# A change to a kernel

A Trainium2 kernel in raw Bass. Each change is traced through the code before it is run; then its result is given, and at the end why.

## The inputs

From the reference program:

~~~python
D_MODEL = 1024
BATCH = 1
SEQ = 512
DEPTH = 2
GRID_W = 64
CTX_LEN = 256
N_MIXERS = 2
N_ATTN_LAYERS = (DEPTH + N_MIXERS - 1) // N_MIXERS
N_RET_LAYERS = DEPTH // N_MIXERS
HEAD_DIM = 64
N_HEADS = D_MODEL // HEAD_DIM
N_KV_HEADS = N_HEADS // 4
GQA_GROUP = N_HEADS // N_KV_HEADS
WINDOW = 128
ATTN_BLOCK = 128
ATTN_PROJ = (N_HEADS + 2 * N_KV_HEADS) * HEAD_DIM
RET_HEADS = D_MODEL // 256
RET_QK_DIM = D_MODEL // RET_HEADS
RET_V_DIM = 2 * D_MODEL // RET_HEADS
RET_VWIDTH = 2 * D_MODEL
RET_CHUNK = 128
RET_PROJ = 2 * D_MODEL + 2 * RET_VWIDTH
D_FF = -(-8 * D_MODEL // (3 * 256)) * 256
ROPE_BASE = 10000.0
EPS = 1e-6
NEG_INF = -1e30
HY_WIDTH = D_MODEL // 4
HY_GROUPS = 4
ATT_WIDTH = D_MODEL // 2
ATT_HEADS = 4
ATT_HEAD_DIM = ATT_WIDTH // (2 * ATT_HEADS)
POOL_WINDOWS = (2, 4, 8, 16)
POOL_WIDTH = D_MODEL - HY_WIDTH - ATT_WIDTH
POOL_GROUP = POOL_WIDTH // len(POOL_WINDOWS)
IN_WIDTH = 3 * HY_WIDTH + 3 * ATT_WIDTH + POOL_WIDTH
ROPE_THETA = 500000.0
def setup_inputs(seed=0):
    out = dict(first_inputs(seed))
    for name, value in second_inputs(seed + 1).items():
        if name != "x":
            out[name + "_2"] = value
    return out
def setup_inputs(seed=0):
    import zlib
    import numpy as np
    out = dict(_drawn_inputs(seed))
    spreads = {}
    factors = {'norm1_g': 4.291,
     'norm2_g': 4.164,
     'attn_q_norm': 8.0,
     'attn_k_norm': 8.0,
     'attn_sink': 8.0,
     'ret_gn_g': 6.874,
     'hy_conv_b_2': 3.981,
     'hy_fb1_2': 5.807,
     'hy_freq1_2': 5.002,
     'hy_fb2_2': 4.341,
     'hy_freq2_2': 5.056,
     'att_lq1_2': 8.0,
     'att_lk1_2': 4.78,
     'att_lk2_2': 9.41,
     'att_subln_g_2': 3.531,
     'pool_b_2': 7.455,
     'pool_scale_2': 3.926,
     'moe_bgc_2': 5.582,
     'moe_bgf_2': 28.236,
     'ple_bg_2': 27.55,
     'att_lq2_2': 3.278}
    for name, (base, spread) in spreads.items():
        noise = np.random.default_rng([zlib.crc32(name.encode()), seed]).standard_normal(out[name].shape)
        drawn = base * np.exp(spread * noise) if base else spread * noise
        out[name] = jnp.asarray(drawn.astype(out[name].dtype))
    for name, factor in factors.items():
        out[name] = (out[name] * factor).astype(out[name].dtype)
    return out
~~~

## The kernel

This version passes the check below. Parts that the changes do not touch are left out, as marked.

~~~python
import itertools
import math
from contextlib import ExitStack
import numpy as np
import concourse.bass as bass
from concourse import mybir
from concourse.alu_op_type import AluOpType as ALU
F32 = mybir.dt.float32
F32R = mybir.dt.float32r
ACT = mybir.ActivationFunctionType
AX = mybir.AxisListType
P = 128
D = 1024
S = 512
# ... lines 15 to 64 left out
    def then_inc(self, sem, by):
        return self
# ... lines 67 to 69 left out
        self.e, self.met, self.at = e, {}, ()
    def wait_ge(self, sem, value):
        if self.met.get(sem.name, 0) < value:
            self.met[sem.name] = value
            if self.e is not None:
                self.e.wait_ge(sem, value)
    def matmul(self, o, w, x, first, last):
        return NOTHING if self.e is None else self.e.matmul(o, w, x, start=first, stop=last)
# ... lines 78 to 83 left out
    def tensor_tensor(self, *a):
        return NOTHING if self.e is None else self.e.tensor_tensor(*a)
# ... lines 86 to 104 left out
        return NOTHING if self.e is None else self.e.dma_start(o, i, cond=used)
# ... lines 106 to 117 left out
        return 0 if self.e is None else self.e.value_load(x, min_val=low, max_val=high)
# ... lines 119 to 123 left out
    def done(self, *events, by=1):
        self.n += by
        for event in events:
            self.table[event] = self.n
        return self.sem, by
    def mark(self, event):
        self.table[event] = self.n
    def at(self, event):
        return self.sem, self.value(event)
    def value(self, event):
        return self.table[event] if self.sure else self.table.get(event, 0)
    def now(self):
        return self.sem, self.n
class Ring:
    def __init__(self, aps):
        self.aps, self.n, self.place, self.back, self.before = aps, 0, {}, {}, ()
# ... lines 140 to 154 left out
def build(nc, io, out):
    ctx = ExitStack()
    with ctx:
# ... lines 158 to 174 left out
        BFR = nc.alloc_sbuf_tensor_at("BFR", [P, NB], F32R, offset=bf_at)
# ... lines 176 to 206 left out
        pe_done, act_done, dve_done, pool_done = (signal("s_" + n) for n in ("pe", "act", "dve", "pool"))
# ... lines 208 to 296 left out
        def lo_upto(pool, event, last=len(UNITS)):
            while W.next_low < len(UNITS):
# ... lines 299 to 307 left out
                pool.tensor_tensor(lo, W.raw_aps[W.raw[u]], hi.bitcast(F32), ALU.subtract).then_inc(*pool_done.done(("lo", u)))
# ... lines 309 to 351 left out
        def pe_project_pair(pe, keys, parts, ready):
            outs = [[take_bank(pe, key + (j,), n) for j, _, n in parts] for key in keys]
            assert W.b == UB
            us = []
            for i, k in itertools.product(range(len(parts)), range(8)):
                j = parts[i][0]
                for z, key in enumerate(keys):
# ... lines 359 to 455 left out
        def dve_norm_lo(dve, s, k, j, n, B):
# ... lines 457 to 459 left out
            dve.scalar_tensor_tensor(HS[j].lo[:, k, :], h, B[:, k:k + 1], HS[j].hf[:, k, :], ALU.add, ALU.subtract).then_inc(
# ... lines 461 to 469 left out
        def pool_norm(pool, s, k, j, n):
# ... lines 471 to 474 left out
            pool.tensor_tensor(HS[j].lo[:, k, :], h, HS[j].hf[:, k, :], ALU.subtract).then_inc(
# ... lines 476 to 689 left out
        KHH, KLL = (BFR[:, a:a + 3072].rearrange("p (g t) -> p g t", g=4) for a in (1280, 4352))
        KHF = BFR[:, 1280:4352].bitcast(F32).rearrange("p (g t) -> p g t", g=4)
# ... lines 692 to 711 left out
                c = 768 * int(role == "rr")
                v = BF[:, 9728 + c:10496 + c] if i in (1, 3) else flat[:, 1536 + c:2304 + c]
            return v[:, 0:S] if j == 0 else v[:, S:T_ALL]
        def hn_before(i):
            return {0: None, 1: None, 2: 0, 3: 1, 4: 2}.get(i, i - 1)
        def fin(i):
            if i in (2, 3):
                return BF[:, 9728 + 768 * i:10496 + 768 * i]
            return flat[:, 768 * (i % 2):768 * (i % 2) + 768]
        def pe_head(pe, key, outs=None):
            if outs is None:
                outs = [take_bank(pe, key + (j,), n) for j, _, n in XP]
            pe_project_to(pe, outs, key, 8, XP, h_pair, h_ready("att"))
        def pe_project_to(pe, outs, key, kt, parts, x, ready, ks=None):
            for k in ks or range(kt):
                w = next_block(pe)
                for j, _, n in parts:
                    for count in ready(k, j):
                        pe.wait_ge(*count)
                for o, (j, _, n) in zip(outs, parts):
                    hi, lo = x(k, j)
                    pe.matmul(o, w[0], hi, k == 0, False)
                    pe.matmul(o, w[0], lo, False, False)
                for i, (o, (j, _, n)) in enumerate(zip(outs, parts)):
                    hi, lo = x(k, j)
                    events = [key + (j,)] if k == kt - 1 else []
                    events += left() if i == len(parts) - 1 else []
                    t = pe.matmul(o, w[1], hi, False, k == kt - 1)
                    if events:
                        t.then_inc(*pe_done.done(*events))
        def head_bank(key, j):
            n = (S, L)[j]
            return bank.of(key + (j,))[:, 0:n] if HEADS.index(key) < 4 else PS[:, 6 + j, 0:n]
        def mean_bank(key, j):
            n = (S, L)[j]
            if HEADS.index(key) < 4:
                return bank.of(("hm", key, j))[:, 0:n]
            return PS[:, 7, L:S] if j else PS[:, 5, :]
        def pe_head_mean(pe, key):
            i = HEADS.index(key)
            for j, _, n in XP:
                if i < 4:
                    take_bank(pe, ("hm", key, j), n)
                else:
                    if i > 4:
                        pe.wait_ge(*act_done.at(("hrr", HEADS[i - 1], j)))
                    if j:
                        pe.wait_ge(*dve_done.at(("hq1", key, 1)))
                    if i == 4 and j == 0:
                        pe.wait_ge(*dve_done.at(("ada", 3)))
                    if i >= 6 and j == 0:
                        pe.wait_ge(*dve_done.at(("x", "att", i // 2 - 3, 1, 6)))
                pe.wait_ge(*act_done.at(("hsq", key, j)))
                pe.matmul(mean_bank(key, j), BD64[:, :], hn(i, "sq", j), True, True).then_inc(*pe_done.done(("hm", key, j)))
        def act_head(act, key):
            i = HEADS.index(key)
            for j, _, n in XP:
                hi_upto(act, key + (j,))
                act.wait_ge(*pe_done.at(key + (j,)))
                if hn_before(i) is not None:
                    act.wait_ge(*(pool_done if j == 0 else dve_done).at(("head", HEADS[hn_before(i)], j)))
                act.activation(hn(i, "sq", j), head_bank(key, j), ACT.Square).then_inc(*act_done.done(("hsq", key, j)))
        def act_head_root(act, key):
            i = HEADS.index(key)
            for j, _, n in XP:
                act.wait_ge(*pe_done.at(("hm", key, j)))
                act.activation(hn(i, "rr", j), mean_bank(key, j), ACT.Sqrt, bias=EPS6).then_inc(*act_done.done(("hrr", key, j)))
                if i < 4:
                    bank.give(("hm", key, j), act_done.now())
        def act_keys(act, m):
            f = fin(m)
            act.wait_ge(*pool_done.at(("head", ("k", m), 0)))
            act.wait_ge(*dve_done.at(("head", ("k", m), 1)))
            act.activation(KHH[0:64, 2 * m, :], f[0:64, :], ACT.Copy).then_inc(*act_done.done())
# ... lines 786 to 801 stand in the diff
            act.wait_ge(*dve_done.at(("head", ("q", 2 * g + m), 1)))
            if g:
                act.wait_ge(*pe_done.at(("st", g - 1, len(TILES) - 1)))
            act.activation(QS[0:64, m, :], fin(i)[0:64, :], ACT.Copy).then_inc(*act_done.done())
            act.activation(QS[64:128, 2 + m, :], fin(i)[64:128, :], ACT.Copy).then_inc(*act_done.done(("queries", g, m)))
        def pool_queries(pool, g, m):
            f = fin(2 + 2 * g + m)
            pool.wait_ge(*act_done.at(("queries", g, m)))
            pool.wait_ge(*pool_done.now())
            pool.tensor_tensor(QS[64:128, m, :], f[0:64, :], QF[0:64, m, :], ALU.subtract).then_inc(*pool_done.done())
            pool.wait_ge(*pool_done.now())
            pool.tensor_tensor(QS[0:64, 2 + m, :], f[64:128, :], QF[64:128, 2 + m, :], ALU.subtract).then_inc(
                *pool_done.done(("queries", g, m)))
            pool.wait_ge(*pool_done.now())
        def dve_head(dve, key):
            i = HEADS.index(key)
            for j, _, n in XP:
                dve.wait_ge(*pe_done.at(key + (j,)))
# ... lines 820 to 826 stand in the diff
                                  ).then_inc(*dve_done.done(("hq1", key, j)))
                if i < 4:
                    bank.give(key + (j,), dve_done.now())
        def dve_head_root(dve, key):
            i = HEADS.index(key)
            for j, _, n in XP:
                rr, q1 = hn(i, "rr", j), hn(i, "q1", j)
                dve.wait_ge(*act_done.at(("hrr", key, j)))
                dve.reciprocal(rr, rr).then_inc(*dve_done.done())
                dve.wait_ge(*dve_done.now())
                dve.tensor_tensor(q1, q1, rr, ALU.mult).then_inc(*dve_done.done(("head", key, j) if j else ("hqr", key)))
                if j == 0:
                    dve.wait_ge(*dve_done.now())
                    dve.stream_shuffle(hn(i, "sq", j), q1, SW16).then_inc(*dve_done.done(("hsw", key)))
        def pool_head(pool, key):
            i = HEADS.index(key)
            q1, sq = hn(i, "q1", 0), hn(i, "sq", 0)
            pool.wait_ge(*const_in["c_a"].at("c_l0"))
            pool.wait_ge(*dve_done.at(("hsw", key)))
            pool.tensor_tensor(q1, q1, COS, ALU.mult).then_inc(*pool_done.done())
            pool.tensor_tensor(sq, sq, SIN, ALU.mult).then_inc(*pool_done.done())
            pool.wait_ge(*pool_done.now())
            pool.tensor_tensor(q1, q1, sq, ALU.add).then_inc(*pool_done.done(("head", key, 0)))
        def span(blk):
            lo, hi = (max(blk - 1, 0), min(blk + 2, 4)) if blk < 4 else (0, 0)
            return lo, hi, (hi - lo) * P
        def key_tiles(blk):
            lo, hi, nl = span(blk)
            return [4, 5] + list(range(lo, hi))
        def masked(blk, kt):
            return None if blk >= 4 or kt >= 4 or kt == blk else int(kt > blk)
        TILES = [(blk, jt) for blk in range(6) for jt in range(len(key_tiles(blk)))]
        LAST = {blk: max(t for t, (b, jt) in enumerate(TILES) if b == blk) for blk in range(6)}
        def place_of(hh):
            return hh // 2 + 2 * (hh % 2)
        def pe_max(pe, g, it):
            blk, hh = it // 4, it % 4
            lo, hi, nl = span(blk)
            o, r = 1024 * (it % 2), 64 * (hh % 2)
            pe.wait_ge(*act_done.at(("queries", g, hh // 2)))
            pe.wait_ge(*act_done.at(("keys", g // 2)))
            pe.wait_ge(*act_done.at("masks"))
            if it >= 2:
                pe.wait_ge(*dve_done.at(("mx", g, it - 2)))
            elif g:
                pe.wait_ge(*act_done.at(("exp", g - 1, len(TILES) - 1)))
                if it:
                    pe.wait_ge(*dve_done.at(("sv", g - 1, 4)))
            w = QS[r:r + 64, place_of(hh), blk * P:blk * P + P]
            k = KHH[r:r + 64, g, :]
            t = pe.matmul(PSF[:, o + 256:o + 512], w, k[:, S:T_ALL], True, True)
            if nl:
                t = pe.matmul(PSF[:, o + 512:o + 512 + nl], w, k[:, lo * P:hi * P], True, False)
                edges = [kt for kt in range(lo, hi) if masked(blk, kt) is not None]
                for kt in edges:
                    c = o + 512 + (kt - lo) * P
                    t = pe.matmul(PSF[:, c:c + P], IDR[:, :], MSR[:, masked(blk, kt), :], False, kt == edges[-1])
            t.then_inc(*pe_done.done(("ms", g, it)))
        def pe_scores(pe, g, t):
            blk, jt = TILES[t]
            kt, o = key_tiles(blk)[jt], PS[:, t % 3, :]
# ... lines 888 to 894 stand in the diff
                pe.wait_ge(*act_done.at(("exp", g, t - 3)))
            pe.matmul(o, ONER, DG[blk % 2], True, False)
            if masked(blk, kt) is not None:
                pe.matmul(o, MSR[:, masked(blk, kt), :], IDR[:, :].unsqueeze(1).to_broadcast([P, 4, P]), False, False)
            pe.matmul(o, KHH[:, g, c:c + P], QS[:, :, q:q + P], False, False)
            pe.matmul(o, KLL[:, g, c:c + P], QS[:, :, q:q + P], False, True).then_inc(*pe_done.done(("st", g, t)))
        def pe_values(pe, g, t):
            blk, jt = TILES[t]
            kt, acc = key_tiles(blk)[jt], PS[:, 3 + blk % 2, :]
            a = 192 * (g // 2) + 64 * (g % 2)
            pe.wait_ge(*act_done.at(("exp", g, t)))
            pe.wait_ge(*act_done.at(("v", kt)))
            if jt == 0 and blk >= 2:
                pe.wait_ge(*dve_done.at(("sv", g, blk - 2)))
            elif jt == 0 and blk == 1 and g:
                pe.wait_ge(*dve_done.at(("x", "att", g - 1, 0, OUT_EARLY[g - 1] - 2)))
            pe.matmul(acc, VD[:, kt, a:a + P], PTB[t % 4], jt == 0, False).then_inc(*pe_done.done(("pv", g, t)))
            if t == LAST[blk]:
                pe.wait_ge(*pool_done.at(("esd", g, blk)))
                pe.matmul(acc, SIDE[:, 64 * (g % 2):64 * (g % 2) + P], ESD[(6 * g + blk) % 2], False, True).then_inc(
                    *pe_done.done(("acc", g, blk)))
        def pe_att(pe):
            pe_head(pe, ("k", 0))
            pe_head(pe, ("k", 1))
            pe_head_mean(pe, ("k", 0))
            pe_head(pe, ("q", 0))
            pe_head_mean(pe, ("k", 1))
            pe_head(pe, ("q", 1))
            pe_head_mean(pe, ("q", 0))
            us = [next_unit(pe), next_unit(pe)]
            for tl in range(6):
                pe_tokens(pe, ("vt", tl), tl, us)
                if tl == 0:
                    pe_head_mean(pe, ("q", 1))
            pe_done.mark(("unit", W.u - 1))
            pe_done.mark(("unit", W.u))
            for n in range(bank.n - 8, bank.n):
                for count in bank.back.get(n, ()):
                    pe.wait_ge(*count)
            bank.n += 4
            for g in range(4):
                if 0 < g < 3:
                    pe_next_head(pe, g, 0, range(0, 4))
                for it in range(24):
                    pe_max(pe, g, it)
                    if 0 < g < 3 and it == 0:
                        pe_next_head(pe, g, 0, range(4, 8))
                    if (g, it) in ADA_AT:
                        pe_ada_pair(pe, ADA_AT[g, it])
                    if (g, it) in ADA_TURN_AT:
                        pe_ada_turn(pe, ADA_TURN_AT[g, it])
                    if g == 0 and 4 <= it < 20 and it % 2:
                        pe_next_head(pe, 0, 0, range(it // 2 - 2, it // 2 - 1))
                    if g and it >= 5 and it % 2 and (it - 5) // 2 < OUT_EARLY[g - 1]:
                        pe_att_out(pe, g - 1, (it - 5) // 2)
                for t in range(len(TILES) + 2):
                    if t < len(TILES):
                        pe_scores(pe, g, t)
                    if t >= 2:
                        pe_values(pe, g, t - 2)
                    if g < 3 and t == 2:
                        pe_head_mean(pe, ("q", 2 * g + 2))
                    if g < 3 and t == 8:
                        pe_next_head(pe, g, 1, range(8))
                    if g < 3 and t == 11:
                        pe_head_mean(pe, ("q", 2 * g + 3))
                if g == 2:
                    pe_done.mark("heads")
            for g, m in OUT_LATE:
                pe_att_out(pe, g, m)
            pe_done.mark(("h used", "att"))
        ADA_AT = {**{(0, 2 * n): 16 + 2 * n for n in range(4)}, **{(0, 10 + 2 * n): 24 + 2 * n for n in range(4)},
                  **{(3, n): 32 + 2 * n for n in range(4)}, **{(3, 12 + n): 40 + 2 * n for n in range(4)}}
        ADA_ROW_AT = {(0, 2): 2, (0, 4): 3, (3, 1): 4, (3, 4): 5}
        ADA_TURN_AT = {(0, 9): 2, (0, 20): 3, (3, 5): 4, (3, 18): 5}
        ADA_TURNED_AT = {(0, 10): 2, (0, 21): 3, (3, 6): 4, (3, 19): 5}
        def pe_ada_pair(pe, m):
            if m == 24:
                pe.wait_ge(*act_done.at(("ada", 2)))
            elif m == 32:
                for j in range(2):
                    pe.wait_ge(*dve_done.at(("hq1", ("q", 7), j)))
                pe.wait_ge(*act_done.at(("hrr", ("q", 7), 1)))
            elif m == 40:
                for j in range(2):
                    pe.wait_ge(*dve_done.at(("x", "att", 2, j, 2)))
            pe_ada_tile(pe, m)
            pe_ada_tile(pe, m + 1)
        def pe_next_head(pe, g, m, ks):
            key = ("q", 2 * g + 2 + m)
            if ks[0] == 0 and (g or m):
                for j in range(2):
                    pe.wait_ge(*dve_done.at(("hq1", ("q", 2 * g + 1 + m), j)))
                    if m and g:
                        pe.wait_ge(*dve_done.at(("x", "att", g - 1, j, 7)))
                pe.wait_ge(*act_done.at(("hrr", ("q", 2 * g + 1 + m), 1)))
            pe_project_to(pe, [PS[:, 6, :], PS[:, 7, 0:L]], key, 8, XP, h_pair, h_ready("att"), ks)
        OUT_EARLY = (8, 8, 4)
        OUT_LATE = [(2, m) for m in range(4, 8)] + [(3, m) for m in range(8)]
        def out_banks(g, m):
            if (g, m) in OUT_LATE:
                return ((6, 7), (0, 1), (2, 5))[OUT_LATE.index((g, m)) % 3]
            return ((4, 5), (6, 7))[m % 2]
        def pe_att_out(pe, g, m):
            a, b = out_banks(g, m)
            if (g, m) in OUT_LATE:
                n = OUT_LATE.index((g, m))
                if n == 2:
                    pe.wait_ge(*dve_done.at(("ada", 5)))
                if n < 3:
                    pe.wait_ge(*act_done.at(("exp", 3, len(TILES) - 1)))
                for j in range(2):
                    pe.wait_ge(*dve_done.at(("x", "att", *((2, j, 3) if n < 3 else (OUT_LATE[n - 3][0], j, OUT_LATE[n - 3][1])))))
            elif m == 0:
                pe.wait_ge(*dve_done.at(("sv", g, 5)))
                pe.wait_ge(*act_done.at(("hrr", ("q", 2 * g + 3), 0)))
            elif m == 1:
                if g == 2:
                    pe.wait_ge(*dve_done.at(("ada", 4)))
                for j in range(2):
                    pe.wait_ge(*dve_done.at(("hq1", ("q", 2 * g + (4 if g < 2 else 3)), j)))
                pe.wait_ge(*act_done.at(("hrr", ("q", 2 * g + 3), 1)))
            else:
                for j in range(2):
                    pe.wait_ge(*dve_done.at(("x", "att", g, j, m - 2)))
            pe_project_to(pe, [PS[:, a, :], PS[:, b, 0:L]], ("att", "out", g, m), 2, XP, lambda k, j: OP[g][j].pair(k),
                          lambda k, j: [pool_done.at(("o", g, b)) for b in (range(4) if j == 0 else (4, 5))])
            if m == 7:
                pe_done.mark(("o used", g))
        def act_att(act):
            act.wait_ge(*const_in["c_a"].at("c_l0"))
            act.activation(MSR, MSK, ACT.Copy).then_inc(*act_done.done())
            act.wait_ge(*dve_done.at("sides"))
            act.activation(ONER, SM[:, 960:1088], ACT.Copy).then_inc(*act_done.done("masks"))
            def values(tl):
                hi_upto(act, ("vt", tl), UNITS.index(("att", 7)))
                act.wait_ge(*pe_done.at(("vt", tl)))
                act.activation(VD[:, tl, :].rearrange("p (a c d) -> p a c d", a=2, c=3)[:, :, 0:3:2, :],
                               bank.of(("vt", tl))[:, 0:256].rearrange("p (a c d) -> p a c d", a=2, c=2), ACT.Copy
                               ).then_inc(*act_done.done(("v", tl)))
                bank.give(("vt", tl), act_done.now())
            act_head(act, ("k", 0))
            act_head(act, ("k", 1))
            act_head_root(act, ("k", 0))
# ... lines 1039 to 1049 stand in the diff
            values(3)
            values(4)
            values(5)
            act_queries(act, 0, 1)
            for g in range(4):
                if 0 < g < 3:
                    act_head(act, ("q", 2 * g + 2))
                for blk in range(6):
                    if (g, blk) in ADA_ROW_AT:
                        act_ada_row(act, ADA_ROW_AT[g, blk])
                    act_sink(act, g, blk)
                    if g and blk == 3:
                        hi_upto(act, ("att", "out", g - 1, 3, 1))
                if 0 < g < 3:
                    hi_upto(act, ("att", "out", g - 1, 7, 1))
                if g == 0:
                    act_head(act, ("q", 2))
                for t in range(len(TILES) + 6):
                    if t < len(TILES):
                        act_exp(act, g, t)
                    if g < 3 and t == 2:
                        hi_upto(act, ("q", 2 * g + 2, 1))
                    if g < 3 and t == 4:
                        act_head_root(act, ("q", 2 * g + 2))
                    if g < 3 and t == 9:
                        act_head(act, ("q", 2 * g + 3))
                    if g < 3 and t == 11:
                        hi_upto(act, ("q", 2 * g + 3, 1))
                    if g < 3 and t == 13:
                        act_head_root(act, ("q", 2 * g + 3))
                    if g < 3 and t == len(TILES):
                        act_queries(act, g + 1, 0)
                        act_queries(act, g + 1, 1)
                    for blk in range(6):
                        if t - 3 == LAST[blk]:
                            act_sums(act, g, blk)
                        if t - 5 == LAST[blk]:
                            act_fold(act, g, blk)
            act_table(act, ACT.Sqrt)
            for g, m in OUT_LATE:
                hi_upto(act, ("att", "out", g, m, 1))
                for j, _, n in XP if g == 3 else ():
                    act_square(act, "ff0", m, j, n, XS[j][:, m, :], dve_done.at(("x", "att", 3, j, m)))
        def act_sink(act, g, blk):
            c = 4 * blk
            act.wait_ge(*dve_done.at(("arg", g, blk)))
            act.activation(es[:, c:c + 4], arg[:, c:c + 4], ACT.Exp).then_inc(*act_done.done(("es", g, blk)))
        def act_exp(act, g, t):
            if t >= 4:
                act.wait_ge(*pe_done.at(("pv", g, t - 4)))
            act.wait_ge(*pe_done.at(("st", g, t)))
            act.activation(PTB[t % 4], PS[:, t % 3, :], ACT.Exp, scale=0.125).then_inc(*act_done.done(("exp", g, t)))
        def act_sums(act, g, blk):
            acc, b = PS[:, 3 + blk % 2, :], 64 * (1 - g % 2)
            act.wait_ge(*pe_done.at(("acc", g, blk)))
            if g or blk:
                act.wait_ge(*dve_done.at(("sv", g, blk - 1) if blk else ("sv", g - 1, 5)))
            act.activation(REC[0:64, :], acc[b:b + 64, 0:256], ACT.Copy).then_inc(*act_done.done())
            act.activation(REC[64:128, :], acc[b:b + 64, 256:512], ACT.Copy).then_inc(*act_done.done(("den", g, blk)))
        def act_fold(act, g, blk):
            o, c = OP[g][0 if blk < 4 else 1], blk * P - (0 if blk < 4 else S)
            act.wait_ge(*dve_done.at(("sv", g, blk)))
            if g:
                act.wait_ge(*pe_done.at(("o used", g - 1) if g < 3 else "heads"))
            act.activation(o.hi[:, :, c:c + P], SV[blk % 2].rearrange("p (a q) -> p a q", a=2), ACT.Copy).then_inc(
                *act_done.done(("o", g, blk)))
        def dve_att(dve):
            dve.memset(SM[:, 960:1088], 1.0).then_inc(*dve_done.done())
            dve.memset(SIDE, 0.0).then_inc(*dve_done.done())
            sink = pc("sink", 0, 16).rearrange("p (g a b) -> p g b a", g=4, a=2)
            dve.tensor_copy(sinkp.rearrange("p (g b a) -> p g b a", g=4, a=2), sink).then_inc(*dve_done.done())
            dve.wait_ge(*dve_done.now())
            dve.tensor_scalar(sink8, sinkp, -8.0, None, ALU.mult).then_inc(*dve_done.done())
            dve.wait_ge(*pe_done.at(("ada", 15)))
            ones = VD[:, :, :].rearrange("p t (a c d) -> p t a c d", a=2, c=3)
            for a in range(2):
                dve.memset(ones[:, :, a, 1, :], 1.0).then_inc(*dve_done.done())
            dve.memset(SIDE[:, 64:128], 1.0).then_inc(*dve_done.done("sides"))
            dve_head(dve, ("k", 0))
            dve_head(dve, ("k", 1))
# ... lines 1130 to 1139 stand in the diff
                    dve_max(dve, g, it)
                    if (g, it) in ADA_TURNED_AT:
                        dve_ada_turned(dve, ADA_TURNED_AT[g, it])
                    if 0 < g < 3 and it == 3:
                        dve_head(dve, ("q", 2 * g + 2))
                    if g and it >= 5 and it % 2 and (it - 5) // 2 < OUT_EARLY[g - 1]:
                        dve_att_out(dve, g - 1, (it - 5) // 2)
                if g == 0:
                    dve_head(dve, ("q", 2))
                for t in range(len(TILES) + 4):
                    if g < 3 and t == 4:
                        dve_head_root(dve, ("q", 2 * g + 2))
                    if g < 3 and t == 10:
                        dve_head(dve, ("q", 2 * g + 3))
                    if g < 3 and t == 13:
                        dve_head_root(dve, ("q", 2 * g + 3))
                    for blk in range(6):
                        if t - 3 == LAST[blk]:
                            dve_fold(dve, g, blk)
            dve.wait_ge(*dve_done.now())
            dve_scales(dve, 0, 3, 0)
            dve_scales(dve, 0, 3, 1)
            for g, m in OUT_LATE:
                for j, _, n in XP if (g, m) == (3, 7) else ():
                    dve_add(dve, "ff0", 6, j, n)
                dve_att_out(dve, g, m)
                for j, _, n in XP if g == 3 and 0 < m < 7 else ():
                    dve_add(dve, "ff0", m - 1, j, n)
        def dve_max(dve, g, it):
            blk, hh = it // 4, it % 4
            o, c, nl = 1024 * (it % 2), 4 * blk, span(blk)[2]
            q = c + place_of(hh)
            dve.wait_ge(*pe_done.at(("ms", g, it)))
            dve.reduce_max(mx[:, q:q + 1], PSF[:, o + 256:o + 512 + nl]).then_inc(*dve_done.done(("mx", g, it)))
            if hh == 3:
                dve.wait_ge(*dve_done.now())
                dve.scalar_tensor_tensor(dmaxr[:, c:c + 4], mx[:, c:c + 4], -1.0, sink8[:, 4 * g:4 * g + 4], ALU.mult, ALU.min
                                         ).then_inc(*dve_done.done(("dmax", g, blk)))
                dve.wait_ge(*dve_done.now())
                dve.scalar_tensor_tensor(arg[:, c:c + 4], dmax[:, c:c + 4], 0.125, sinkp[:, 4 * g:4 * g + 4], ALU.mult, ALU.add
                                         ).then_inc(*dve_done.done(("arg", g, blk)))
        def dve_fold(dve, g, blk):
            acc, sv = PS[:, 3 + blk % 2, :], SV[blk % 2]
            a = slice(64 * (g % 2), 64 * (g % 2) + 64)
            dve.wait_ge(*act_done.at(("den", g, blk)))
            dve.reciprocal(REC, REC).then_inc(*dve_done.done())
            dve.wait_ge(*dve_done.now())
            if blk >= 2 or g:
                dve.wait_ge(*pool_done.at(("o", g, blk - 2) if blk >= 2 else ("o", g - 1, blk + 4)))
            dve.tensor_tensor(sv[0:64, :], acc[a, 0:256], REC[0:64, :], ALU.mult).then_inc(*dve_done.done())
            dve.tensor_tensor(sv[64:128, :], acc[a, 256:512], REC[64:128, :], ALU.mult).then_inc(
                *dve_done.done(("sv", g, blk)))
        def dve_att_out(dve, g, m):
            for j, _, n in XP:
                key = ("att", "out", g, m, j)
                dve.wait_ge(*pe_done.at(key))
                if g:
                    dve.wait_ge(*dve_done.at(("x", "att", g - 1, j, m)))
                x = XS[j][:, m, :]
                dve.scalar_tensor_tensor(x, PS[:, out_banks(g, m)[j], 0:n], mods[0][:, j, 16 + m:17 + m], x, ALU.mult, ALU.add).then_inc(
                    *dve_done.done(("x", "att", g, j, m), ("x", "att", j, m)))
        def pool_diagonals(pool, g, blk):
            c = 4 * blk
            eye = IDT[:, :].unsqueeze(1).to_broadcast([P, 4, P])
            pool.wait_ge(*dve_done.at(("arg", g, blk)))
            n = 6 * g + blk - 2
            if n >= 0:
                pool.wait_ge(*pe_done.at(("st", n // 6, LAST[n % 6])))
            pool.tensor_tensor(DG[blk % 2].rearrange("p (h q) -> p h q", h=4), eye,
                               dmax[:, c:c + 4].unsqueeze(2).to_broadcast([P, 4, P]), ALU.mult).then_inc(
                *pool_done.done(("dg", g, blk)))
        def pool_sink(pool, g, blk):
            c = 4 * blk
            eye = IDT[:, :].unsqueeze(1).to_broadcast([P, 4, P])
            pool.wait_ge(*act_done.at(("es", g, blk)))
            n = 6 * g + blk - 2
            if n >= 0:
                pool.wait_ge(*pe_done.at(("acc", n // 6, n % 6)))
            pool.tensor_tensor(ESD[n % 2].rearrange("p (h q) -> p h q", h=4), eye,
                               es[:, c:c + 4].unsqueeze(2).to_broadcast([P, 4, P]), ALU.mult).then_inc(
                *pool_done.done(("esd", g, blk)))
        def pool_att(pool):
            lo_upto(pool, ("k", 0, 1))
            pool_head(pool, ("k", 0))
            lo_upto(pool, ("k", 1, 1))
            lo_upto(pool, ("q", 0, 1))
            pool_head(pool, ("k", 1))
            lo_upto(pool, ("q", 1, 1))
            pool_head(pool, ("q", 0))
            pool_queries(pool, 0, 0)
# ... lines 1230 to 1235 stand in the diff
                    pool_queries(pool, g, 1)
                for blk in range(2):
                    pool_diagonals(pool, g, blk)
                    pool_sink(pool, g, blk)
                if g:
                    lo_upto(pool, ("att", "out", g - 1, OUT_EARLY[g - 1] - 1, 1))
                for t in range(len(TILES) + 6):
                    for blk in range(2, 6):
                        if t == LAST[blk - 2] + 1:
                            pool_diagonals(pool, g, blk)
                    for blk in range(6):
                        if blk >= 2 and t == LAST[blk - 2] + 3:
                            pool_sink(pool, g, blk)
                        if t - 5 == LAST[blk]:
                            pool_fold(pool, g, blk)
                    if g < 3 and t == 7:
                        pool_head(pool, ("q", 2 * g + 2))
                    if g < 3 and t == 9:
                        lo_upto(pool, ("q", 2 * g + 2, 1))
                    if g < 3 and t == 16:
                        pool_head(pool, ("q", 2 * g + 3))
                    if g < 3 and t == 20:
                        lo_upto(pool, ("q", 2 * g + 3, 1))
            for g, m in OUT_LATE:
                lo_upto(pool, ("att", "out", g, m, 1))
        def pool_fold(pool, g, blk):
            o, c = OP[g][0 if blk < 4 else 1], blk * P - (0 if blk < 4 else S)
            pool.wait_ge(*act_done.at(("o", g, blk)))
            pool.tensor_tensor(o.lo[:, :, c:c + P], SV[blk % 2].rearrange("p (a q) -> p a q", a=2), o.hf[:, :, c:c + P],
                               ALU.subtract).then_inc(*pool_done.done(("o", g, blk)))
        A_PAIR = [Pair(12288, 4, S), Pair(16384, 4, L)]
        act_ring = ring([scr(0), scr(1), scr(2), scr(3)])
        ZERO = BF[:, 12544:13056]
        def ada1_tiles(c, f):
            n = sum(CHUNKS[:c]) + f
            return range(min(3 * max(n - 1, 0), 48), min(3 * n, 48))
        def pe_ff(pe, s, i, parts, following):
            rms_pe(pe, s, parts)
            for c, nf in enumerate(CHUNKS):
                for f in range(nf):
                    if c == f == 0:
                        pe_project_pair(pe, [(s, "gate", 0, 0), (s, "up", 0, 0)], parts, h_ready(s))
                        continue
                    pe_project(pe, (s, "gate", c, f), 8, parts, h_pair)
                    pe_project(pe, (s, "up", c, f), 8, parts, h_pair)
                if c == len(CHUNKS) - 1:
                    pe_done.mark(("h used", s))
                pe_outputs(pe, (s, "out", c), nf, parts, lambda f, j: A_PAIR[j].pair(f),
                           lambda f, j: [pool_done.at((s, "act", c, f, j))])
                pe_done.mark((s, "a used", c))
        def act_ff(act, s, i, parts, before, following, square):
            rms_act(act, s, parts, AB[i][1][1], before)
            act_table(act, ACT.Silu)
            for c, nf in enumerate(CHUNKS):
                for f in range(nf):
                    if s == "ff0":
                        act_zero_rows(act, sum(CHUNKS[:c]) + f)
                        if c == 0 and f == 1:
                            act.wait_ge(*const_in["c_f"].at("crow"))
                            act.activation(BF[:, 9088:11136], BF[:, 9088:11136], ACT.Silu).then_inc(*act_done.done("crow"))
                    for j, _, n in parts:
                        hi_upto(act, (s, "gate", c, f, j))
                        v = act_ring.take((s, c, f, j))[:, 0:n]
                        for count in act_ring.empty((s, c, f, j)):
                            act.wait_ge(*count)
                        act.wait_ge(*pe_done.at((s, "gate", c, f, j)))
                        act.activation(v, bank.of((s, "gate", c, f, j))[:, 0:n], ACT.Silu).then_inc(
                            *act_done.done((s, "silu", c, f, j)))
                        bank.give((s, "gate", c, f, j), act_done.now())
                    for j, _, n in parts:
                        act.wait_ge(*dve_done.at((s, "act", c, f, j)))
                        if c:
                            act.wait_ge(*pe_done.at((s, "a used", c - 1)))
# ... lines 1309 to 1360 left out
        def pool_ff(pool, s, i, parts, before):
            rms_pool(pool, s, parts, before)
            for c, nf in enumerate(CHUNKS):
                for f in range(nf):
                    for j, _, n in parts:
                        lo_upto(pool, (s, "gate", c, f, j))
                    for j, _, n in parts:
                        pool.wait_ge(*act_done.at((s, "act", c, f, j)))
                        pool.tensor_tensor(A_PAIR[j].lo[:, f, :], act_ring.of((s, c, f, j))[:, 0:n], A_PAIR[j].hf[:, f, :],
                                           ALU.subtract).then_inc(*pool_done.done((s, "act", c, f, j)))
# ... lines 1371 to 1506 left out
        def dve_ret(dve):
# ... lines 1508 to 1511 left out
            for h in range(4):
# ... lines 1513 to 1547 left out
                for e in range(4):
                    dve.tensor_tensor(OS[e], OS[e], bank.of(("rmean", h)), ALU.subtract).then_inc(*dve_done.done(("rc", h, e)))
# ... lines 1550 to 1609 left out
        def pool_ret(pool):
            rms_pool(pool, "ret", XP, "ff0")
            for h in range(4):
# ... lines 1613 to 1632 left out
                for e in range(4):
# ... lines 1634 to 1638 left out
                    pool.tensor_tensor(YP.lo[:, e, :], OS[e], YP.hf[:, e, :], ALU.subtract).then_inc(
# ... lines 1640 to 1666 left out
        def dve_layer_norm(dve, s, g, b, before):
            dve.wait_ge(*pe_done.at(("mu", s)))
            dve.wait_ge(*dve_done.now())
            for k in range(8):
                dve.tensor_tensor(X[:, k, :], X[:, k, :], bank.of(("mu", s)), ALU.subtract).then_inc(*dve_done.done(("c", s, k)))
# ... lines 1672 to 2154 left out
        def dve_frequencies(dve, i, m):
# ... lines 2156 to 2166 left out
            dve.tensor_tensor(YF[m], YF[m], FTT, ALU.subtract).then_inc(*dve_done.done())
# ... lines 2168 to 2216 left out
        def dve_pooling(dve, i, c):
# ... lines 2218 to 2249 left out
            dve.tensor_tensor(R, R, raw, ALU.subtract).then_inc(*dve_done.done(("pm", i, c)))
# ... lines 2251 to 2256 left out
        def pool_put(pool, i, k, x):
            pool.wait_ge(*act_done.at(("y", i, k)))
            pool.tensor_tensor(Y2.lo[:, k, :], x, Y2.hf[:, k, :], ALU.subtract).then_inc(*pool_done.done(("y", i, k)))
# ... lines 2260 to 2267 left out
        def pool_mix(pool, i):
            pool.wait_ge(*act_done.at(("wg", i)))
            pool.tensor_tensor(WG[:, 1, :], wg, WG[:, 0, :].bitcast(F32), ALU.subtract).then_inc(*pool_done.done(("wg", i)))
# ... lines 2271 to 2273 left out
            for m in range(6):
                lo_upto(pool, ("u", i, m, 0))
                if m >= 2:
# ... lines 2277 to 2280 left out
                    pool.tensor_tensor(VK[:, k, 1, 256:512], a, b, ALU.subtract).then_inc(*pool_done.done(("vk", i, k)))
# ... lines 2282 to 2436 left out
        def dve_route(dve, i):
# ... lines 2438 to 2446 left out
            def first_max(dst, src, mxv):
# ... lines 2448 to 2453 left out
                for c in range(1, 4):
                    tt(v4(dst)[:, :, c], v4(dst)[:, :, c], nf, ALU.mult)
                    own()
                    if c < 3:
                        tt(nf, nf, v4(dst)[:, :, c], ALU.subtract)
# ... lines 2459 to 2466 left out
            tt(v4(e16), LGT[:, :, 0:4], gmx.unsqueeze(2).to_broadcast([P, 4, 4]), ALU.subtract, ("e16", i))
# ... lines 2468 to 2483 left out
            tt(w2, m2, m1, ALU.subtract, ("w2", i))
# ... lines 2485 to 2543 left out
            tt(size, upto, sums, ALU.subtract)
# ... lines 2545 to 2561 left out
            ts(after[:, 0, :], ranks[0][:, 7:23], found[:, 1:2], -float(len(PLACES)), ALU.subtract, ALU.is_le)
# ... lines 2563 to 2596 left out
        def pool_route(pool, i):
            for z in range(2):
                pool.wait_ge(*act_done.at(("pt", i, z)))
                pool.tensor_tensor(PT.lo[:, z, :], PTS[z], PT.hf[:, z, :], ALU.subtract).then_inc(*pool_done.done(("pt", i, z)))
# ... lines 2601 to 2896 left out
        def dve_experts(dve, i):
# ... lines 2898 to 2918 left out
            def centre(tl):
# ... lines 2920 to 2922 left out
                dve.tensor_tensor(tokens(tl), tokens(tl), mu, ALU.subtract).then_inc(*dve_done.done(("c2", i, tl)))
# ... lines 2924 to 3179 left out
    for n, (at, w) in PCOLS.items():
# ... lines 3181 to 3244 left out
~~~

## The check

Each version is built for the chip and then run in the instruction-level simulator with its race detector on. The run must end, and the outputs must be finite and agree with the reference within bounds. A version can fail by a data race, a semaphore race, a deadlock, NaN or inf, wrong values, a read of memory that it has not written, or a refusal by the build. The simulator fills memory that was never written with NaN and refuses most reads of bytes that still belong to an earlier tile. The race detector takes semaphore waits and drains, with what follows from them, as order. Queue order serves between TensorE's matmuls and transposes, except in the row-tile case below; on another engine it does not order a compute instruction's write after an earlier compute instruction's read, whatever the distance. It also counts as data races, when nothing orders them, two engines on one PSUM bank and 32-partition quadrant, reads included; two matmuls from different row tiles of one tiling mode into one bank and quadrant; and two Pool instructions in which different Q7 cores both read or both write the same 16 partitions, the cores being counted from each operand's start partition. A wait on an engine's compute instruction covers its earlier compute instructions. Most reads of SBUF or PSUM bytes last written under another tensor's name are refused, padding included.

## Change 1, to the kernel above

~~~diff
--- before.py
+++ after.py
@@ -786,16 +786,16 @@
             act.activation(KHH[64:128, 2 * m + 1, :], f[64:128, :], ACT.Copy).then_inc(*act_done.done(("khi", m)))
             act.activation(KHH[64:128, 2 * m, :], f[0:64, :], ACT.Copy).then_inc(*act_done.done())
             act.activation(KHH[0:64, 2 * m + 1, :], f[64:128, :], ACT.Copy).then_inc(*act_done.done(("keys", m)))
-        def dve_keys(dve, m):
+        def pool_keys(pool, m):
             f = fin(m)
-            dve.wait_ge(*pool_done.at(("head", ("k", m), 0)))
-            dve.wait_ge(*act_done.at(("khi", m)))
-            dve.wait_ge(*dve_done.at(("head", ("k", m), 1)))
+            pool.wait_ge(*pool_done.at(("head", ("k", m), 0)))
+            pool.wait_ge(*act_done.at(("khi", m)))
+            pool.wait_ge(*dve_done.at(("head", ("k", m), 1)))
             for r in (0, 64):
                 for h in (0, 64):
                     g = 2 * m + h // 64
-                    dve.tensor_tensor(KLL[r:r + 64, g, :], f[h:h + 64, :], KHF[h:h + 64, g, :], ALU.subtract).then_inc(
-                        *dve_done.done(("keys", m)))
+                    pool.tensor_tensor(KLL[r:r + 64, g, :], f[h:h + 64, :], KHF[h:h + 64, g, :], ALU.subtract).then_inc(
+                        *pool_done.done(("keys", m)))
         def act_queries(act, g, m):
             i = 2 + 2 * g + m
             act.wait_ge(*pool_done.at(("head", ("q", 2 * g + m), 0)))
@@ -820,7 +820,7 @@
                 dve.wait_ge(*act_done.at(("hsq", key, j)))
                 if i in (4, 5):
                     dve.wait_ge(*act_done.at(("keys", i - 4)))
-                    dve.wait_ge(*dve_done.at(("keys", i - 4)))
+                    dve.wait_ge(*pool_done.at(("keys", i - 4)))
                 elif i >= 6:
                     dve.wait_ge(*pool_done.at(("queries", (i - 4) // 2, i % 2)))
                 dve.tensor_scalar(hn(i, "q1", j), head_bank(key, j), pc("kn" if key[0] == "k" else "qn"), None, ALU.mult
@@ -888,7 +888,7 @@
             c, q = kt * P, blk * P
             for m in range(2):
                 pe.wait_ge(*pool_done.at(("queries", g, m)))
-            pe.wait_ge(*dve_done.at(("keys", g // 2)))
+            pe.wait_ge(*pool_done.at(("keys", g // 2)))
             pe.wait_ge(*dve_done.at(("mx", g, 23)))
             pe.wait_ge(*pool_done.at(("dg", g, blk)))
             if t >= 3:
@@ -1039,11 +1039,11 @@
             act_head(act, ("q", 0))
             act_head_root(act, ("k", 1))
             act_keys(act, 0)
+            act_head_root(act, ("q", 0))
             act_head(act, ("q", 1))
-            act_head_root(act, ("q", 0))
-            act_keys(act, 1)
             values(0)
             act_head_root(act, ("q", 1))
+            act_keys(act, 1)
             values(1)
             values(2)
             act_queries(act, 0, 0)
@@ -1130,10 +1130,8 @@
             dve_head_root(dve, ("k", 0))
             dve_head(dve, ("q", 0))
             dve_head_root(dve, ("k", 1))
-            dve_keys(dve, 0)
             dve_head(dve, ("q", 1))
             dve_head_root(dve, ("q", 0))
-            dve_keys(dve, 1)
             dve_head_root(dve, ("q", 1))
             for g in range(4):
                 for it in range(24):
@@ -1230,6 +1228,8 @@
             pool_head(pool, ("q", 1))
             pool_queries(pool, 0, 1)
             lo_upto(pool, ("vt", 5), UNITS.index(("att", 7)))
+            pool_keys(pool, 0)
+            pool_keys(pool, 1)
             for g in range(4):
                 if g:
                     pool_queries(pool, g, 0)
~~~

### Trace

1. The diff, hunk by hunk.
- Hunk 1: `dve_keys` becomes `pool_keys`; its three waits and four subtracts move from VectorE to GpSimd; writes `KLL`, reads `fin(m)` and `KHF`; event `("keys", m)` moves from `dve_done` to `pool_done`.
- Hunk 2: `dve_head` for i = 4, 5 waits on `pool_done` `("keys", i - 4)`.
- Hunk 3: `pe_scores` waits on `pool_done` `("keys", g // 2)`.
- Hunk 4: ScalarE order: `act_head_root(("q", 0))` before `act_head(("q", 1))`; `act_keys(1)` after `act_head_root(("q", 1))`.
- Hunk 5: two `dve_keys` calls removed from `dve_att`.
- Hunk 6: `pool_keys(pool, 0)` and `pool_keys(pool, 1)` added to `pool_att` before the g loop.

2. Hunk 4, the new ScalarE sequence: head k0, head k1, root k0, head q0, root k1, keys 0, root q0, head q1, values 0, root q1, keys 1. `act_head_root(("q", 0))` waits `pe_done.at(("hm", ("q", 0), j))`. TensorE runs `pe_head(("q", 1))` and then `pe_head_mean(("q", 0))`. Can TensorE reach that mean without the `act_head(("q", 1))` call that now comes later?

3. `pe_head_mean(("q", 0))` (i = 2) waits `act_done.at(("hsq", ("q", 0), j))`, met earlier, and takes a bank. `pe_head(("q", 1))` calls `next_block(pe)` for its weights. The weights come as a pair `w[0]`, `w[1]`; `lo_upto` shows the low part as `raw - hi`, and ScalarE calls `hi_upto(act, key + (j,))` at the top of `act_head`. If the call in `act_head(("q", 1))` is the one that makes the high part of the q1 weights, then ScalarE would wait at root q0 for TensorE, and TensorE for ScalarE.

4. Test against the printed order. Later on, `hi_upto(act, ("q", 2 * g + 2, 1))` stands after `act_head(("q", 2g+2))`, and GpSimd calls `lo_upto(pool, ("k", 0, 1))` first of all in `pool_att`. In `act_head`, `hi_upto(act, key + (j,))` precedes `act.wait_ge(pe_done.at(key + (j,)))`. In `act_att` no `hi_upto` precedes `act_head(("k", 0))`, so that call is the first chance in this phase for the k0 unit. In the g loop, `pe_next_head(pe, g, 1, range(8))` at t == 8 projects q(2g+3), while ScalarE reaches `act_head(("q", 2g+3))` at t == 9 and calls `hi_upto(("q", 2g+2, 1))` at t == 2; GpSimd calls `lo_upto(("q", 2g+2, 1))` at t == 9 and `lo_upto(("q", 2g+3, 1))` at t == 20, long after that head is projected. The low part of a unit is needed before its projection, so `lo_upto(event)` prepares units that lie ahead of the event, not the event's own unit. The bodies of `hi_upto` and `lo_upto` are left out; the printed calls point to lookahead, and no deadlock is shown here.

5. Bank ring for hunk 4. Takes in order: k0 (2), k1 (2), hm k0 (2), q0 (2), hm k1 (2), q1 (2), hm q0 (2). With eight banks, hm k1 reuses the k0 banks, q1 the k1 banks, hm q0 the hm k0 banks, given back by root k0. q1 needs `dve_head(("k", 1))`, which needs only hsq k1. None of these needs `act_head(("q", 1))`. VectorE runs `dve_head(("q", 1))` before `dve_head_root(("q", 0))`: hsq q1 needs `pool_done` head k1 (`hn_before(3)` = 1), which needs `dve_head_root(("k", 1))`, issued before it. GpSimd's `lo_upto(("q", 1, 1))` after head k1 lies outside that chain. `act_keys(1)` late: its readers `pe_max` and `pe_scores` (g ≥ 2) and `pool_keys(1)`, and `dve_head` i = 5, which overwrites `fin(1)`, all wait on `("keys", 1)` or `("khi", 1)`. The cycle does not form.

6. Hunk 6, placement. `pool_keys(1)` waits khi 1, made before `values(1)`, while `pool_queries(0, 1)` ahead of it already waited for `act_queries(0, 1)`, which is later. `pe_scores(0, 0)` waits keys 0 and `("dg", 0, 0)`; `dve_head(("q", 2))` waits keys 0 after the max loop. GpSimd waits on nothing from those. `fin(0)`, `fin(1)` are overwritten by hn of i = 4, 5 under those waits; `hn(4, "sq")` writes were ordered earlier through `hn_before(4)` = 2 and address a separate slice as far as printed. `act_head(("q", 2))` writes "sq", not `fin`. Closed by the hunk 2 waits.

7. Hunk 1, legality. All operands are SBUF. Both inputs start at h, the output at r; `pool_queries` has the same shape (out 64, ins 0) on GpSimd with a `BFR`-style output. The build accepts this form.

8. Hunk 1, the loop by hand for m = 0, with no wait between the four instructions:
- A: r = 0, h = 0, g = 0: writes `KLL[0:64, 0]`, reads `f[0:64]`, `KHF[0:64, 0]`.
- B: r = 0, h = 64, g = 1: writes `KLL[0:64, 1]`, reads `f[64:128]`, `KHF[64:128, 1]`.
- C: r = 64, h = 0, g = 0: writes `KLL[64:128, 0]`, reads `f[0:64]`.
- D: r = 64, h = 64, g = 1: writes `KLL[64:128, 1]`, reads `f[64:128]`.
Each operand covers 64 partitions, cores 0 to 3 counted from its start partition.

9. Is any 16-partition group read, or written, by different cores in two unordered instructions? Reads: A and C read partitions 0–15 with core 0, B and D read 64–79 with core 0; A against B reads disjoint partitions. Writes: A and B write 0–15 with core 0; C and D write 64–79 with core 0. Within one `pool_keys` call the core numbering agrees, and B reading 64–79 against C writing 64–79 is a read against a write of different bytes. For m = 1, the first wait `pool_done.at(("head", ("k", 1), 0))` is an old count and does not order it after m = 0, but the patterns are identical.

10. Neighbours on GpSimd. Before: `lo_upto(pool, ("vt", 5), ...)` issues 128-partition subtracts, where partitions 64–79 belong to core 4; `pool_queries` ends with `pool.wait_ge(*pool_done.now())`, but any subtract issued by this `lo_upto` comes after it. After: `pool_keys(1)` has no closing wait, and the next instruction is `pool_diagonals(0, 0)`, which waits only `dve_done` `("arg", 0, 0)`; n = −2, so no TensorE wait. It reads `IDT` and `dmax` over 128 partitions (64–79 by core 4) and writes `DG[0]` over 128 partitions (64–79 by core 4). D of `pool_keys(1)` reads 64–79 by core 0 and writes 64–79 by core 0.

11. Does `("arg", 0, 0)` follow `pool_done` keys 1? It follows `("ms", 0, 3)`, which waits ScalarE queries, keys and masks; no path runs through the GpSimd keys count. The two instructions are unordered. The Trainium skill, GPSIMD Engine Reference, states that consecutive Pool instructions are no barrier between Q7 cores. The passing `pool_queries` brackets its offset instructions with `pool_done.now()` waits before, between and after; `pool_keys` has none of them. The check counts different cores both reading or both writing the same 16 partitions as a race.

12. Weighing. The missing bracket waits give an unordered pair on every schedule: D against `pool_diagonals(0, 0)`, and B or C against a preceding `lo_upto` subtract. A deadlock from hunk 4 depends on unseen lookahead and is not shown. The forecast is a data race on GpSimd.

Verdict before the run: it fails with a data race (chance of passing: 12 in 100).

### Result

The version failed with a data race.

~~~text
RaceCondition: Serialization hazard (Pool instruction with Q7 core 4 reading SBUF partitions 64-79 then Pool instruction with Q7 core 0 reading SBUF partitions 64-79): the earlier instruction is Pool instruction #37 and engine Pool is only synchronized with Pool instructions through #36 when the current instruction issues; two Q7 cores both reading, or both writing, the same 16 SBUF partitions at the same time can corrupt data and hang the Pool engine (seen on trn2 hardware). Make the Pool engine wait for the earlier instruction's completion before it issues the current one.
Earlier instruction:
I-33893 :  PL TensorTensor wait:S[s_pool]>=31 out=[dt.float32r@WL_set+1024:[[3072, 128], [1, 1024]]] in=[dt.float32@RAW_set+1024:[[2048, 128], [1, 1024]], dt.float32@WH_set+1024:[[3072, 128], [1, 1024]]] op=AluOpType.subtract  update:S[s_pool]++1
Current instruction:
I-33895 :  PL TensorTensor out=[dt.float32r@BFR_50_set+5120:[[13056, 64], [1, 768]]] in=[dt.float32@SCR_set+294912:[[4608, 64], [1, 768]], dt.float32@BFR_50_set+837632:[[13056, 64], [1, 768]]] op=AluOpType.subtract  update:S[s_pool]++1
~~~

## Trying a fix

Step 12 found it: #37 is the `lo_upto` subtract, with core 4 on partitions 64-79; I-33895 is step 8's B for m = 0, with core 0 there. Only #36 is waited for. A repair needs own-count waits before the four subtracts and, for step 10's `pool_diagonals`, after them.

~~~diff
--- before.py
+++ after.py
@@ -792,4 +792,5 @@
             pool.wait_ge(*act_done.at(("khi", m)))
             pool.wait_ge(*dve_done.at(("head", ("k", m), 1)))
+            pool.wait_ge(*pool_done.now())
             for r in (0, 64):
                 for h in (0, 64):
@@ -797,4 +798,5 @@
                     pool.tensor_tensor(KLL[r:r + 64, g, :], f[h:h + 64, :], KHF[h:h + 64, g, :], ALU.subtract).then_inc(
                         *pool_done.done(("keys", m)))
+            pool.wait_ge(*pool_done.now())
         def act_queries(act, g, m):
             i = 2 + 2 * g + m
~~~

The first wait covers the `lo_upto` subtract before any operand starts at partition 64; the last covers the key subtracts before `pool_diagonals` starts at 0. Inside one call every group keeps its core number, so no wait is needed there. Both waits name counts already issued on GpSimd, so they add no cycle. A fault elsewhere, perhaps from the new ScalarE order, could still show, but GpSimd had already passed the later query waits. Chance of passing: 90 in 100.

The patched version passed the check.

The run confirms that the two waits cure the race; the patched version was not run on a chip. The closing wait also covers the pair with `pool_diagonals`, which no run tested alone. It gives up the overlap of `pool_keys(pool, 0)` with `pool_keys(pool, 1)`, though their core numbers agree. The second call's opening wait is already met there, so `wait_ge` emits nothing. The try says that a repair needs own-count waits around the four subtracts, which is too strict: by the core numbers, one wait before the first call and one after the second are enough, and order through another engine's count would serve too. The subtracts stay on GpSimd.

## Why change 1 failed

The rule comes from the message and the check: two Q7 cores must not both read, or both write, the same 16 partitions unordered, and queue order does not order them. The kernel before the change ran these subtracts on VectorE, outside that rule, and `pool_queries` has its own `pool_done.now()` waits. The message reports corruption and hangs on trn2.

The trace in hindsight. The trace's forecast was right. Step 10 decided it, by noting that a `lo_upto` subtract comes after the closing wait of `pool_queries`. Step 12 named the reported pair, B against that subtract, but listed it behind D against `pool_diagonals`, which issues later.

Step 5's "needs only hsq k1" leaves out that `dve_head` also waits on `pe_done.at(key + (j,))`; `act_head` waits on that count before it makes hsq, so the step's conclusion stands.

Steps 3 to 6 and 10 rested on the left-out `hi_upto`, `lo_upto`, `take_bank` or `hn`. Step 7 argued by analogy, and the build confirmed it.

The deadlock doubt over hunk 4 is settled: the patched version keeps the changed ScalarE order, and its run ended.

To carry over. When an instruction is put on GpSimd or moved in its queue, number the Q7 cores from each operand's start partition for it and for the Pool instructions before and after it. Check that semaphore waits or a drain, on Pool's own completion count or through another engine, order any pair where different cores both read or both write the same 16 partitions.
